# A change to a kernel

A Trainium2 kernel in Tile. Each change is traced through the code before it is run; then its result is given, and at the end why.

## The inputs

From the reference program:

~~~python
D_MODEL = 1024
BATCH = 1
SEQ = 512
DEPTH = 2
HEAD_DIM = 64
N_Q_HEADS = 8
N_KV_HEADS = 2
GQA_GROUP = N_Q_HEADS // N_KV_HEADS
WINDOW = 128
ROPE_THETA = 10000.0
RET_HEADS = 4
RET_QK_DIM = 128
RET_V_DIM = 2 * RET_QK_DIM
RET_CHUNK = 128
RET_THETA = 10000.0
D_FF = 4 * D_MODEL
EPS = 1e-6
ATT_Q = N_Q_HEADS * HEAD_DIM
ATT_KV = N_KV_HEADS * HEAD_DIM
RET_QK = RET_HEADS * RET_QK_DIM
RET_V = RET_HEADS * RET_V_DIM
SPLIT_SIZES = (ATT_Q, ATT_KV, ATT_KV, RET_QK, RET_QK, RET_V, RET_V, D_MODEL, D_MODEL)
W_IN = sum(SPLIT_SIZES)
SPLIT_POINTS = tuple(int(v) for v in np.cumsum(SPLIT_SIZES)[:-1])
GRID_W = 64
CTX_LEN = 256
D_MIX = D_MODEL
D_MLSTM = D_MIX // 2
D_NA = D_MIX - D_MLSTM
H_MLSTM = D_MLSTM // HEAD_DIM
H_NA = D_NA // HEAD_DIM
N_GATE = 4 * H_MLSTM
D_IN = 4 * D_MLSTM + 3 * D_NA + N_GATE
MLSTM_CHUNK = 64
NA_ROWS_MAX = 8
NA_COLS = 16
D_FF_2 = 4 * D_MODEL
N_MOD = 6
ROPE_BASE = 10000.0
F_BIAS_LO = 3.0
F_BIAS_HI = 6.0
_drawn_inputs = setup_inputs
def setup_inputs(seed=0):
    out = dict(first_inputs(seed))
    for name, value in second_inputs(seed + 1).items():
        if name != "x":
            out[name + "_2"] = value
    return out
def setup_inputs(seed=0):
    import zlib
    import numpy as np
    out = dict(_drawn_inputs(seed))
    spreads = {}
    factors = {'sinks': 6.938,
     'norm1_g_2': 5.777,
     'mlstm_norm_g_2': 8.0,
     'rpb_2': 8.0,
     'norm2_g_2': 4.381,
     'final_g_2': 2.844}
    for name, (base, spread) in spreads.items():
        noise = np.random.default_rng([zlib.crc32(name.encode()), seed]).standard_normal(out[name].shape)
        drawn = base * np.exp(spread * noise) if base else spread * noise
        out[name] = jnp.asarray(drawn.astype(out[name].dtype))
    for name, factor in factors.items():
        out[name] = (out[name] * factor).astype(out[name].dtype)
    return out
~~~

## The kernel

This version passes the check below. Parts that the changes do not touch are left out, as marked.

~~~python
import itertools
import numpy as np
import concourse.bass as bass
from concourse import mybir
F32 = mybir.dt.float32
F32R = mybir.dt.float32r
AF = mybir.ActivationFunctionType
ALU = mybir.AluOpType
AX = mybir.AxisListType
PSUM = bass.MemoryType.PSUM
NEG = -1.0e30
EPS = 1e-6
T = 512
D = 1024
KT = 8
NU = 53
FF = 4096
Z_IN = 6912
def host_constants():
    c = {}
    c["c_id"] = np.eye(128, dtype=np.float32)
    pos = np.arange(T, dtype=np.float64)
# ... lines 23 to 61 left out
    def win(lo, kc):
        return np.where((kc >= lo) & (kc <= lo + 15), 0.0, NEG)
    def patch(c0, w):
        return np.tile(np.arange(c0, c0 + w), 8)[None]
# ... lines 66 to 71 left out
def lay_out(a):
    r = np.pad(np.asarray(a), ((0, 0), (0, 0), (0, 0), (8, 8)))
    return np.ascontiguousarray(r[:, :, ::-1, ::-1])
def woven(main, nmain, side, nside):
    j = 0
    for i, _ in enumerate(main):
        while side is not None and j * nmain < (i + 1) * nside:
            j += 1
            if next(side, StopIteration) is StopIteration:
                side = None
        yield
    if side is not None:
        yield from side
def weave(main, nmain, side, nside):
    run(woven(main, nmain, side, nside))
def run(*gens):
    for g in gens:
        for _ in g:
            pass
def staged(n, *stages):
    for i in range(n + len(stages) - 1):
        for d in reversed(range(len(stages))):
            if 0 <= i - d < n:
                stages[d](i - d)
        yield
def chain(*gens):
    for g in gens:
        yield from g
class Net:
    def __init__(self, tc, A, out):
        self.tc = tc
        self.nc = tc.nc
        self.A = A
        self.out = out
        self.n = 0
        self.marks = None
    def mark(self, label):
        if self.marks is not None:
            self.marks.append((self.nc.next_id(), label))
    def nm(self, base):
        self.n += 1
        return f"{base}_{self.n}"
    def pool(self, name, bufs=1, space=None):
        if space is None:
            return self.tc.tile_pool(name=name, bufs=bufs)
        return self.tc.tile_pool(name=name, bufs=bufs, space=space)
    def t(self, pool, shape, dt=F32, tag=None, bufs=None):
        tag = tag or self.nm("t")
        kw = {} if bufs is None else {"bufs": bufs}
        return pool.tile(shape, dt, name=self.nm(tag), tag=tag, **kw)
    def u(self, n=T, dt=F32):
        return self.t(self.up, [128, T], dt, "u")[:, :n]
    def ps(self, tag):
        return self.t(self.pp[tag], [128, 512], F32, tag)
    def packed(self, n):
        while True:
            if n == T:
                yield self.u()
            else:
                two = self.u()
                yield two[:, 0:n]
                yield two[:, n : 2 * n]
    def pair(self, n):
        if n == T:
            return self.u(T, F32R), self.u(T, F32R)
        t = self.u(T, F32R)
        return t[:, 0:n], t[:, n : 2 * n]
    def split(self, src, n=T, into=None):
        nc = self.nc
        hi, lo = into or self.pair(n)
        nc.scalar.activation(hi, src, AF.Copy)
        nc.vector.tensor_tensor(lo, src, hi.bitcast(F32), op=ALU.subtract)
        return hi, lo
    def scaled_split(self, src, g):
        nc = self.nc
        hi, lo = self.pair(T)
        nc.scalar.activation(hi, src, AF.Copy, scale=g)
        nc.vector.scalar_tensor_tensor(lo, src, g, hi.bitcast(F32), op0=ALU.mult, op1=ALU.subtract)
        return hi, lo
    def w_load(self, ap, kt, cols):
        st = self.t(self.wp, [128, 2048], F32, "wst", 2)
        v = st[:, : kt * cols].rearrange("p (k c) -> p k c", k=kt)
        self.nc.sync.dma_start(out=v, in_=ap.rearrange("(k p) c -> p k c", p=128))
        return v
    def w_split(self, v, kt, cols):
        nc = self.nc
        hi = self.t(self.wp, [128, 1024], F32R, "whi", 3)
        lo = self.t(self.wp, [128, 1024], F32R, "wlo", 3)
        h = hi[:, : kt * cols].rearrange("p (k c) -> p k c", k=kt)
        l = lo[:, : kt * cols].rearrange("p (k c) -> p k c", k=kt)
        nc.scalar.activation(h, v, AF.Copy)
        nc.vector.tensor_tensor(l, v, h.bitcast(F32), op=ALU.subtract)
        return h, l
    def w_tiles(self, ap, kt):
        C = ap.shape[1]
        per = 2048 // (kt * 128)
        for c0 in range(0, C, per * 128):
            n = min(per * 128, C - c0)
            v = self.w_load(ap[:, c0 : c0 + n], kt, n)
            for j in range(0, n, 128):
                yield self.w_split(v[:, :, j : j + 128], kt, 128)
    def mm3(self, ps, wh, wl, xh, xl, first, last):
        mm = self.nc.tensor.matmul
        mm(out=ps, lhsT=wh, rhs=xh, start=first, stop=False)
        mm(out=ps, lhsT=wh, rhs=xl, start=False, stop=False)
        mm(out=ps, lhsT=wl, rhs=xh, start=False, stop=last)
    def gemm_t(self, w, xs, n, kt, order=None):
        wh, wl = w
        ps = self.ps("g")[:, :n]
        order = list(order or range(kt))
        for k in order:
            self.mm3(ps, wh[:, k], wl[:, k], xs[k][0], xs[k][1], k == order[0], k == order[-1])
        return ps
    def products(self, ap, xs, n, kt, sink, order=None):
        for i, w in enumerate(self.w_tiles(ap, kt)):
            sink(i, self.gemm_t(w, xs, n, kt, order))
            yield
# ... lines 189 to 207 left out
    def sq_acc(self, acc, src, first, n=T):
        nc = self.nc
        if first:
            nc.scalar.activation(acc, src, AF.Square)
        else:
            s = self.u(n)
            nc.scalar.activation(s, src, AF.Square)
            nc.vector.tensor_tensor(acc, acc, s, op=ALU.add)
    def rstd_cols(self, col, v, n):
        nc = self.nc
        sh = list(col.shape)
        m, s, y = [self.t(self.sp, [128, 16], F32, f"rs{i}", 2)[:, : sh[1]] for i in range(3)]
        nc.vector.tensor_scalar(m, v, 1.0 / n, EPS, op0=ALU.mult, op1=ALU.add)
        nc.scalar.activation(s, m, AF.Sqrt)
        nc.vector.reciprocal(s, s)
        nc.vector.tensor_tensor(y, s, s, op=ALU.mult)
        nc.vector.tensor_tensor(y, y, m, op=ALU.mult)
        nc.vector.tensor_scalar(y, y, -0.5, 1.5, op0=ALU.mult, op1=ALU.add)
        nc.vector.tensor_tensor(col, s, y, op=ALU.mult)
    def tok_sums(self, ps, accs, nb):
        mm = self.nc.tensor.matmul
        for b in range(nb):
            for i, a in enumerate(accs):
                mm(out=ps[:, b : b + 1], lhsT=a[:, b * 128 : (b + 1) * 128], rhs=self.ones[:, 0:1],
                   start=i == 0, stop=i == len(accs) - 1)
    def bcast(self, ps, col, nb):
        for b in range(nb):
            self.nc.tensor.matmul(out=ps[:, b * 128 : (b + 1) * 128],
                                  lhsT=col[:, b : b + 1].broadcast_to([128, 128]),
                                  rhs=self.ident, start=True, stop=True)
# ... lines 238 to 247 left out
            nc.vector.tensor_tensor(src, col, col, op=ALU.mult)
        pb = self.ps("t")
        self.bcast(pb, src, nb)
        row = self.u(n)
        nc.vector.tensor_copy(row, pb[:, :n])
        return col, row
    def transposes(self, srcs, n):
        for k in range(KT):
            ps = self.ps("g")
            for b in range(n // 128):
                self.nc.tensor.transpose(ps[:, b * 128 : (b + 1) * 128],
                                         srcs[b][k // 4][:, (k % 4) * 128 : (k % 4 + 1) * 128], self.ident)
            yield k, ps[:, :n]
    def load_tokens(self, ap, n):
        srcs = []
        for b in range(n // 128):
            srcs.append([self.u(), self.u()])
            for c in range(2):
                self.nc.sync.dma_start(out=srcs[b][c], in_=ap[b * 128 : (b + 1) * 128, c * T : (c + 1) * T])
        return srcs
    def get_x(self, d, n=T):
        src = self.packed(n)
        xs = []
        for k in range(KT):
            xs.append(next(src))
            self.nc.sync.dma_start(out=xs[k], in_=d[k])
        return xs
    def put_x(self, xs, d):
        for k in range(KT):
            self.nc.sync.dma_start(out=d[k], in_=xs[k])
    def swap_dma(self, dst, src, kind):
        dma = self.nc.sync.dma_start
        if kind == 0:
            for b in range(4):
                dma(out=dst[32 * b : 32 * b + 32], in_=src[32 * (b ^ 1) : 32 * (b ^ 1) + 32])
        else:
            dma(out=dst[0:128:2], in_=src[1:128:2])
            dma(out=dst[1:128:2], in_=src[0:128:2])
    def rotate(self, ps, cos, sin, kind):
        nc = self.nc
        z, zs = self.u(), self.u()
        nc.scalar.activation(z, ps, AF.Copy)
        self.swap_dma(zs, z, kind)
        nc.vector.tensor_tensor(z, z, cos, op=ALU.mult)
        nc.gpsimd.tensor_tensor(zs, zs, sin, op=ALU.mult)
        nc.vector.tensor_tensor(z, z, zs, op=ALU.add)
        return z
    def key_pairs(self, z, p0, n):
        nc = self.nc
        h2, l2 = self.pair(n)
        src = z[p0 : p0 + 64]
        nc.scalar.activation(h2[0:64], src, AF.Copy)
        nc.scalar.activation(h2[64:128], src, AF.Copy)
        same = h2[p0 : p0 + 64].bitcast(F32)
        nc.vector.tensor_tensor(l2[0:64], src, same, op=ALU.subtract)
        nc.vector.tensor_tensor(l2[64:128], src, same, op=ALU.subtract)
        return h2, l2
    def query_stack(self, z, p0, n, perm=None):
        nc = self.nc
        qs = self.u(n, F32R)
        o = 64 - p0
        src = z[p0 : p0 + 64]
        a, b = qs[p0 : p0 + 64], qs[o : o + 64]
        if perm is not None:
            src, a, b = perm(src, False), perm(a, True), perm(b, True)
        nc.scalar.activation(a, src, AF.Copy)
        nc.vector.tensor_tensor(b, src, a.bitcast(F32), op=ALU.subtract)
        return qs
    def consts(self):
        nc, A = self.nc, self.A
        cp = self.cp
        self.ident = self.t(cp, [128, 128])
        nc.sync.dma_start(out=self.ident, in_=A["c_id"])
        self.ones = self.t(cp, [128, 1])
        nc.gpsimd.memset(self.ones, 1.0)
    def attention(self, zq, zk, av, sink8, ao):
        nc = self.nc
        V = nc.vector
        mm = nc.tensor.matmul
        keys, qs, pairs, units = {}, {}, {}, {}
        def prep(p):
            if p % 2 == 0:
                keys[p // 2] = self.key_pairs(zk, 64 * (p // 2), T)
            qs[p] = [self.query_stack(zq[p], 64 * j, T) for j in range(2)]
        def scores(i):
            p, b = divmod(i, 4)
            if i == 0:
                prep(0)
            if b == 0:
                pairs[p] = [self.t(self.bp, [128, 4, 2], F32, tag, 3) for tag in ("mx", "den")]
            if b == 2 and p < 3:
                prep(p + 1)
            kh, kl = keys[p // 2]
            nb = 1 if b == 0 else 2
            nk = 128 * nb
            k0 = (b + 1 - nb) * 128
            S = self.ps("s").rearrange("p (j k) -> p j k", j=2)
            mx, den = pairs[p][:2]
            ss = self.u().rearrange("p (j k) -> p j k", j=2)
            nm = self.t(self.bp, [128, 2], F32, "nm", 3)
            for j in range(2):
                lq = qs[p][j][:, b * 128 : (b + 1) * 128]
                mm(out=S[:, j, :nk], lhsT=lq, rhs=kh[:, k0 : k0 + nk], start=True, stop=False)
                mm(out=S[:, j, :nk], lhsT=lq, rhs=kl[:, k0 : k0 + nk], start=False, stop=True)
            for j in range(2):
                V.tensor_tensor_reduce(ss[:, j, :nk], S[:, j, :nk], self.band[:, 256 - nk :], 1.0,
                                       sink8[:, 2 * p + j : 2 * p + j + 1], ALU.add, ALU.max, mx[:, b, j : j + 1])
            V.tensor_scalar(nm, mx[:, b], -0.125, None, op0=ALU.mult)
            for j in range(2):
                nc.scalar.activation(ss[:, j, :nk], ss[:, j, :nk], AF.Exp, bias=nm[:, j : j + 1], scale=0.125,
                                     accum_out=den[:, b, j : j + 1])
            units[i] = (nb, k0, ss)
        def turn(i):
            nb, k0, ss = units[i]
            pt = self.ps("t")
            for c in range(nb):
                for j in range(2):
                    nc.tensor.transpose(pt[:, (2 * c + j) * 128 : (2 * c + j + 1) * 128],
                                        ss[:, j, c * 128 : (c + 1) * 128], self.ident)
            P = self.u()
            if i % 2 == 0:
                nc.scalar.activation(P[:, : 256 * nb], pt[:, : 256 * nb], AF.Copy)
            else:
                V.tensor_copy(P[:, : 256 * nb], pt[:, : 256 * nb])
            units[i] = (nb, k0, P)
        def values(i):
            p, b = divmod(i, 4)
            nb, k0, P = units[i]
            if b == 0:
                pairs[p].append(self.na_pair())
            po = pairs[p][2]
            g = 64 * (p // 2)
            for j in range(2):
                for c in range(nb):
                    mm(out=po[:, b, j], lhsT=P[:, (2 * c + j) * 128 : (2 * c + j + 1) * 128],
                       rhs=av[:, k0 // 128 + c, g : g + 64], start=c == 0, stop=c == nb - 1)
            if b == 3:
                mx, den, _ = pairs[p]
                V.tensor_tensor(mx, sink8[:, 2 * p : 2 * p + 2].unsqueeze(1).broadcast_to([128, 4, 2]), mx, op=ALU.subtract)
                nc.scalar.activation(mx, mx, AF.Exp, scale=0.125)
                V.tensor_tensor(den, den, mx, op=ALU.add)
                pairs[p] = self.na_norm(po, den, 4)
        def finish(i):
            if i % 4 == 3:
                self.na_finish(pairs[i // 4], 4, None, ao)
        return staged(16, scores, turn, values, finish)
    def retention(self, h, q, k, v, gate, rt):
        nc = self.nc
        sm = []
        for jb in range(4):
            n = T - 128 * jb
            ps = self.ps("s")
            js = slice(128 * jb, 128 * jb + 128)
            self.mm3(ps[:, :n], k[0][:, js], k[1][:, js], q[0][:, 128 * jb :], q[1][:, 128 * jb :], True, True)
            s = self.u()
            nc.vector.tensor_tensor(s[:, :n], ps[:, :n], self.dec[:, h, :n], op=ALU.mult)
            sm.append(s)
        yield
        rs, sq = [], []
        for e in range(2):
            ps = self.ps("t")
            for jb in range(4):
                nc.tensor.matmul(out=ps[:, 128 * jb :], lhsT=v[:, jb, 128 * e : 128 * e + 128],
                                 rhs=sm[jb][:, : T - 128 * jb], start=jb == 0, stop=jb == 3)
            r, s = self.u(), self.u()
            nc.scalar.activation(r, ps, AF.Copy)
            nc.scalar.activation(s, ps, AF.Square)
            rs.append(r)
            sq.append(s)
            yield
        ps = self.ps("o")
        self.tok_sums(ps, sq, 4)
        col = self.t(self.sp, [128, 4], F32, "rc", 2)
        self.rstd_cols(col, ps[:, 0:4], 256)
        gt = gate()
        for e in range(2):
            nc.gpsimd.tensor_tensor(rs[e], rs[e], gt[e], op=ALU.mult)
        yield
        pb = self.ps("t")
        self.bcast(pb, col, 4)
        for e in range(2):
            nc.vector.tensor_tensor(rs[e], rs[e], pb, op=ALU.mult)
            rt.append(self.split(rs[e]))
        yield
    def silu_gate(self, ps, row):
        nc = self.nc
        z, s = self.u(), self.u()
        nc.vector.tensor_tensor(z, ps, row, op=ALU.mult)
        nc.scalar.activation(s, z, AF.Sigmoid)
        nc.gpsimd.tensor_tensor(z, z, s, op=ALU.mult)
        return z
    def sig_gate(self, ps, row):
        nc = self.nc
        z = self.u()
        nc.vector.tensor_tensor(z, ps, row, op=ALU.mult)
        nc.scalar.activation(z, z, AF.Sigmoid)
        return z
    def mlp(self, w1, w2, xs, n, done, parts=4):
        nc = self.nc
        F = FF // parts
        for q in range(parts):
            us = []
            def up(i, ps):
                r = self.u(n)
                nc.scalar.activation(r, ps, AF.Relu)
                nc.vector.tensor_tensor(r, r, ps, op=ALU.mult)
                us.append(self.split(r, n))
            yield from self.products(w1[:, q * F : (q + 1) * F], xs, n, KT, up)
            yield from self.products(w2[q * F : (q + 1) * F, :], us, n, F // 128, lambda m, ps: done(q, m, ps))
    def first_block(self):
        nc, A = self.nc, self.A
        with self.pool("b1") as self.bp:
            srcs = self.load_tokens(A["x"][0], T)
            self.consts()
            gm = self.gm = self.t(self.cp, [128, 5, KT])
            rows = self.u()
            for i, (nm, l) in enumerate((("g_mix", 0), ("g_mix", 1), ("g_mlp", 0), ("g_mlp", 1), ("g_final", None))):
                src = A[nm] if l is None else A[nm][l]
                nc.sync.dma_start(out=rows[8 * i : 8 * i + 8, 0:128], in_=src.rearrange("(k p) -> k p", p=128))
            ps = self.ps("t")
            nc.tensor.transpose(ps[:, 0:40], rows[0:40, 0:128], self.ident[0:40, 0:40])
            nc.vector.tensor_copy(gm, ps[:, 0:40].rearrange("p (i k) -> p i k", i=5))
            acc = self.u()
            xs, hs = [], []
            for k, ps in self.transposes(srcs, T):
                xs.append(self.u())
                nc.vector.tensor_copy(xs[k], ps)
                hs.append(self.scaled_split(xs[k], gm[:, 0, k : k + 1]))
                self.sq_acc(acc, xs[k], k == 0)
            self.put_x(xs, self.xd)
            self.band = self.t(self.bp, [128, 256])
            nc.sync.dma_start(out=self.band, in_=A["c_band"])
            self.dec = self.t(self.bp, [128, 4, T])
            nc.sync.dma_start(out=self.dec, in_=A["c_dec"])
            sink8 = self.t(self.bp, [128, 16])
            nc.sync.dma_start(out=sink8, in_=A["sinks"].rearrange("l h -> (l h)").unsqueeze(0).broadcast_to([128, 16]))
            nc.vector.tensor_scalar(sink8, sink8, 8.0, None, op0=ALU.mult)
            for l in range(2):
                xs, acc, hs = self.hybrid(l, acc, hs, gm, sink8[:, 8 * l : 8 * l + 8])
        return xs, acc
    def final_norm(self, xs, acc, hx):
        _, row = self.rms_end(acc)
        yield
        acc = self.u()
        for k in range(KT):
            self.nc.vector.scalar_tensor_tensor(xs[k], xs[k], self.gm[:, 4, k : k + 1], row, op0=ALU.mult, op1=ALU.mult)
            self.sq_acc(acc, xs[k], k == 0)
            yield
        yield from self.modulate(xs, acc, self.mods[0], 0, 0, T, hx)
        self.put_x(xs, self.xd)
    def hybrid(self, l, acc, hs, gm, sink8):
        nc, A = self.nc, self.A
        w_in = A["w_in"][l]
        self.mark(f"z{l}")
        col, row = self.rms_end(acc)
        rot = self.t(self.bp, [128, 4, T], F32, "rot", 1)
        nc.sync.dma_start(out=rot, in_=A["c_rot"])
        for i in range(2):
            nc.vector.tensor_tensor(rot[:, i], rot[:, i], row, op=ALU.mult)
        nc.gpsimd.tensor_tensor(rot[:, 2:4], rot[:, 2:4], row.unsqueeze(1).broadcast_to([128, 2, T]), op=ALU.mult)
        z = []
        run(self.products(w_in[:, 0:640], hs, T, KT, lambda i, ps: z.append(self.rotate(ps, rot[:, 0], rot[:, 1], 0))))
        av = self.t(self.bp, [128, 4, 128], F32, "av", 1)
        run(self.tok_products(w_in[:, 640:768], hs, 4,
                              lambda b, ps: nc.scalar.activation(av[:, b], ps, AF.Copy, scale=col[:, b : b + 1])))
        qk, vs = [], []
        def projections():
            for h in range(4):
                for o in (768, 1280):
                    yield from self.products(
                        w_in[:, o + 128 * h : o + 128 * h + 128], hs, T, KT,
                        lambda i, ps: qk.append(self.split(self.rotate(ps, rot[:, 2], rot[:, 3], 1))))
                v = self.t(self.bp, [128, 4, 256], F32, "rv", 4)
                vs.append(v)
                yield from self.tok_products(
                    w_in[:, 1792 + 256 * h : 2048 + 256 * h], hs, 4,
                    lambda b, ps: nc.scalar.activation(v[:, b], ps, AF.Copy, scale=col[:, b : b + 1]))
        ao = []
        self.mark(f"att{l}")
        weave(projections(), 24, self.attention(z[:4], z[4], av, sink8, ao), 19)
        self.mark(f"ret{l}")
        rt, gates, sg = [], [], []
        def ret_gates(h):
            return self.products(w_in[:, 2816 + 256 * h : 3072 + 256 * h], hs, T, KT,
                                 lambda i, ps: gates.append(self.silu_gate(ps, row)))
        def mix_gates(m):
            for o in (3840, 4864):
                yield from self.products(w_in[:, o + 128 * m : o + 128 * m + 256], hs, T, KT,
                                         lambda i, ps: sg.append(self.sig_gate(ps, row)))
        def ret(h):
            return self.retention(h, qk[2 * h], qk[2 * h + 1], vs[h], lambda: gates[2 * h : 2 * h + 2], rt)
        run(ret_gates(0))
        for h in range(3):
# ... lines 541 to 566 left out
        def add_mix(m, ps):
            nc.vector.tensor_tensor(xs[m], xs[m], ps, op=ALU.add)
            hs.append(self.scaled_split(xs[m], gm[:, 2 + l, m : m + 1]))
            self.sq_acc(acc, xs[m], m == 0)
# ... lines 571 to 575 left out
        def done(q, m, ps):
            t = self.u()
            nc.vector.tensor_tensor(t, ps, r2, op=ALU.mult)
            nc.vector.tensor_tensor(xs[m], xs[m], t, op=ALU.add)
            if q == 3:
                if l == 0:
                    nxt.append(self.scaled_split(xs[m], gm[:, 1, m : m + 1]))
                self.sq_acc(acc2, xs[m], m == 0)
# ... lines 584 to 590 left out
    def store_x(self, xs, dst):
        nc = self.nc
        for b in range(4):
            for c in range(2):
                o = self.u()
                ps = self.ps("g")
                for k in range(4):
                    nc.tensor.transpose(ps[:, k * 128 : (k + 1) * 128], xs[4 * c + k][:, b * 128 : (b + 1) * 128], self.ident)
                nc.vector.tensor_copy(o, ps)
                nc.sync.dma_start(out=dst[b * 128 : (b + 1) * 128, c * T : (c + 1) * T], in_=o)
# ... lines 601 to 655 left out
    def modulate(self, xs, acc, mod, which, c, n, hs):
        nc = self.nc
        _, row = self.rms_end(acc, n=n)
        sh = lambda k: mod[:, 24 * which + k, c : c + 1]
        sc = lambda k: mod[:, 24 * which + 8 + k, c : c + 1]
        if n != T:
            h = self.t(self.hp, [128, KT, 2, n], F32R, "hc", 1)
# ... lines 663 to 686 left out
    def gate_rows(self, ps, bias, n, m0, res):
        nc = self.nc
        nch = n // 128
        V = nc.vector
        row = lambda: self.u(n)[0:64]
        ig = row()
        V.tensor_scalar(ig, ps[0:64], bias[0:64], None, op0=ALU.add)
# ... lines 694 to 741 left out
        yield
        g = lambda ap: ap.rearrange("p (c t) -> p c t", t=128)
        mb = lambda i: pe[:, i, 0:nch].unsqueeze(2).broadcast_to([64, nch, 128])
        tmp = row()
        V.tensor_tensor(g(tmp), g(a), mb(0), op=ALU.add)
# ... lines 747 to 763 left out
    def gate_cols(self, rows, n):
        nc = self.nc
        V = nc.vector
# ... lines 767 to 785 left out
    def mlstm_states(self, km, vaug, gates, C, n, st):
        nc = self.nc
        V = nc.vector
# ... lines 789 to 822 left out
    def mlstm_out(self, km, qm, vaug, gates, n, st, so, ys):
        nc = self.nc
        V = nc.vector
        dr, cols, _, _ = gates
        St = st["St"]
        nch = n // 128
        g = lambda ap: ap.rearrange("p (c t) -> p c t", t=128)
        qw, Ws, Ss, Hs = {}, {}, {}, {}
        def weights(i):
# ... lines 832 to 843 left out
            W = Ws[i] = self.u(n)
# ... lines 845 to 849 left out
        def scores(i):
            p, j, d = i // 4, i // 2 % 2, i % 2
            p0 = 64 * j
            if d == 0:
                S = Ss[i] = self.ps("s")
                for c in range(nch):
                    cs = slice(128 * c, 128 * c + 128)
                    nc.tensor.matmul(out=S[:, cs], lhsT=km[p][p0 : p0 + 64, cs], rhs=qm[p][p0 : p0 + 64, cs], start=True, stop=True)
            V.scalar_tensor_tensor(Ws[i], Ss[i - d][:, :n], 0.125, Ws[i], op0=ALU.mult, op1=ALU.mult)
        def outs(i):
            p, j, d = i // 4, i // 2 % 2, i % 2
            h, p0 = 2 * p + j, 64 * j
            W = Ws.pop(i)
            o = self.ps("t")[:, : 65 * nch].rearrange("p (c e) -> p c e", e=65)
            for c in range(nch):
                cs = slice(128 * c, 128 * c + 128)
                nc.tensor.matmul(out=o[:, c], lhsT=W[:, cs], rhs=vaug[:, c, h], start=True, stop=False)
                nc.tensor.matmul(out=o[:, c], lhsT=qw[p][d][p0 : p0 + 64, cs], rhs=St[p0 : p0 + 64, p, d, c], start=False, stop=True)
            den = self.t(self.bp, [128, 4], F32, "mden", 3)[:, :nch]
            V.scalar_tensor_tensor(den, o[:, :, 64], -1.0, cols[:, 0:nch, 3, d, h], op0=ALU.mult, op1=ALU.max)
            V.tensor_tensor(den, den, o[:, :, 64], op=ALU.max)
            V.reciprocal(den, den)
            rb = den.unsqueeze(2).broadcast_to([128, nch, 64])
            if i % 4 == 0:
                Hs[p] = self.u(n)
            H = Hs[p].rearrange("p (c j e) -> p c j e", j=2, e=64)
            dst = H[:, :, j]
            if d == 0:
                V.tensor_tensor(dst, o[:, :, 0:64], rb, op=ALU.mult)
            else:
                tv = self.u(n)[:, : 64 * nch].rearrange("p (c e) -> p c e", e=64)
                V.tensor_tensor(tv, o[:, :, 0:64], rb, op=ALU.mult)
                V.tensor_tensor(dst, dst, tv, op=ALU.add)
            if i % 4 == 3:
                self.head_norm(Hs[p], p, so, n)
        def turn(i):
            if i % 4 != 3:
                return
            ps = self.ps("t")
            for c in range(nch):
                nc.tensor.transpose(ps[:, 128 * c : 128 * c + 128], Hs[i // 4][:, 128 * c : 128 * c + 128], self.ident)
            ys.append(self.split(ps[:, :n], n))
        return staged(16, weights, lambda i: None, scores, outs, lambda i: None, turn)
    def head_norm(self, H, p, so, n):
        nc = self.nc
        V = nc.vector
        nch = n // 128
        nh = 2 * nch
        hv = H.rearrange("p (h e) -> p h e", e=64)
        wide = lambda ap: ap.unsqueeze(2).broadcast_to([128, nh, 64])
        mu, var, rs = [self.t(self.bp, [128, 8], F32, tag, 2)[:, :nh] for tag in ("mu", "var", "hrs")]
        V.tensor_reduce(mu, hv, axis=AX.X, op=ALU.add)
        V.tensor_scalar(mu, mu, -1.0 / 64, None, op0=ALU.mult)
        V.tensor_tensor(hv, hv, wide(mu), op=ALU.add)
        sq = self.u(n)
        nc.scalar.activation(sq, H, AF.Square)
        V.tensor_reduce(var, sq.rearrange("p (h e) -> p h e", e=64), axis=AX.X, op=ALU.add)
        for c in range(nch):
            cs = slice(128 * c, 128 * c + 128)
            nc.gpsimd.tensor_tensor(H[:, cs], H[:, cs], so[c][:, 128 * p : 128 * p + 128], op=ALU.mult)
        self.rstd_cols(rs, var, 64)
        V.tensor_tensor(hv, hv, wide(rs), op=ALU.mult)
    def out_gate(self, w, hs, n, l, so):
        nc = self.nc
        mg = self.u()
        nc.sync.dma_start(out=mg, in_=self.A["mlstm_norm_g_2"][l].unsqueeze(0).broadcast_to([128, T]))
        so += [self.u() for _ in range(n // 128)]
        for c0 in range(0, T, 256):
            yield from self.tok_products(
                w[:, 1536 + c0 : 1792 + c0], hs, n // 128,
                lambda b, ps: nc.scalar.activation(so[b][:, c0 : c0 + 256], ps, AF.Sigmoid))
        for b in range(n // 128):
            nc.gpsimd.tensor_tensor(so[b], so[b], mg, op=ALU.mult)
    def proj(self, w, hs, n, res, scale=1.0):
        src = self.packed(n)
        def sink(i, ps):
            res.append(next(src))
            self.nc.scalar.activation(res[-1], ps, AF.Copy, scale=scale)
        return self.products(w, hs, n, KT, sink)
    def v_aug(self, w, hs, n, st):
        nc = self.nc
        nch = n // 128
        va = st["va"] = self.t(self.bp, [128, 4, 8, 65], F32, "va", 1)[:, :nch]
        nc.gpsimd.memset(va[:, :, :, 64:65], 1.0)
        for c0 in range(0, T, 256):
            yield from self.tok_products(
                w[:, c0 : c0 + 256], hs, nch,
                lambda b, ps: nc.scalar.activation(va[:, b, c0 // 64 : c0 // 64 + 4, 0:64],
                                                   ps.rearrange("p (h e) -> p h e", e=64), AF.Copy))
    def na_pair(self, tag="o"):
        return self.ps(tag).rearrange("p (b j e) -> p b j e", j=2, e=64)
    def na_norm(self, po, den, nb):
        V = self.nc.vector
        V.reciprocal(den[:, 0:nb], den[:, 0:nb])
        ot = self.u(128 * nb)
        V.tensor_tensor(ot.rearrange("p (b e) -> p b e", e=64), po[:, 0:nb].rearrange("p b j e -> p (b j) e"),
                        den[:, 0:nb].rearrange("p b j -> p (b j)").unsqueeze(2).broadcast_to([128, 2 * nb, 64]), op=ALU.mult)
        return ot
    def na_finish(self, ot, nb, perm, ys):
        nc = self.nc
        n = 128 * nb
        pt = self.ps("t")
        for b in range(nb):
            nc.tensor.transpose(pt[:, 128 * b : 128 * b + 128], ot[:, 128 * b : 128 * b + 128], self.ident)
        hi, lo = self.pair(n)
        src = pt[:, :n]
        a, b_, s = (hi, lo, src) if perm is None else (perm(hi, False), perm(lo, False), perm(src, True))
        nc.scalar.activation(a, s, AF.Copy)
        nc.vector.tensor_tensor(b_, s, a.bitcast(F32), op=ALU.subtract)
        ys.append((hi, lo))
    def na_ctx(self, zq, zk, vc, ys):
        nc = self.nc
        mm = nc.tensor.matmul
        heads, pairs, units = {}, {}, {}
        def prep(h):
            heads[h] = (self.key_pairs(zk[h // 2], 64 * (h % 2), 256), self.query_stack(zq[h // 2], 64 * (h % 2), 256))
        def scores(i):
            h, b = divmod(i, 2)
            if i == 0:
                prep(0)
            if b == 0 and h < 7:
                prep(h + 1)
            if i % 4 == 0:
                pairs[h // 2] = [self.t(self.bp, [128, 4, 2], F32, "nden", 3)]
            (kh, kl), qs = heads[h]
            S = self.ps("s")[:, 0:256]
            lq = qs[:, 128 * b : 128 * b + 128]
            mm(out=S, lhsT=lq, rhs=kh, start=True, stop=False)
            mm(out=S, lhsT=lq, rhs=kl, start=False, stop=True)
            mx = self.t(self.bp, [128, 2], F32, "nmx", 3)[:, 0:1]
            nc.vector.tensor_reduce(mx, S, axis=AX.X, op=ALU.max)
            nc.vector.tensor_scalar(mx, mx, -1.0, None, op0=ALU.mult)
            P = units[i] = self.u(256)
            nc.scalar.activation(P, S, AF.Exp, bias=mx, accum_out=pairs[h // 2][0][:, b, h % 2 : h % 2 + 1])
        def turn(i):
            P = units[i]
            pt = self.ps("t")
            for c in range(2):
                nc.tensor.transpose(pt[:, 128 * c : 128 * c + 128], P[:, 128 * c : 128 * c + 128], self.ident)
            PT = units[i] = self.u(256)
            nc.vector.tensor_copy(PT, pt[:, 0:256])
        def values(i):
            h, b = divmod(i, 2)
            p, j = h // 2, h % 2
            PT = units.pop(i)
            if i % 4 == 0:
                pairs[p].append(self.na_pair())
            den, po = pairs[p]
            for c in range(2):
                mm(out=po[:, b, j], lhsT=PT[:, 128 * c : 128 * c + 128], rhs=vc[c][:, 64 * h : 64 * h + 64],
                   start=c == 0, stop=c == 1)
            if i % 4 == 3:
                pairs[p] = self.na_norm(po, den, 2)
        def finish(i):
            if i % 4 == 3:
                self.na_finish(pairs[i // 4], 2, None, ys)
        return staged(16, scores, turn, values, finish)
    def bias_table(self, l, h):
        nc = self.nc
        raw = self.t(self.bp, [128, 8, 32], F32, "braw", 2)
        rp = self.A["rpb_pad"]
        for qr in range(8):
            off = rp[l, h, qr, 0:1].offset
            src = bass.AP(rp.tensor, off, [[1, 16], [47, 8], [1, 32]])
            nc.sync.dma_start(out=raw[16 * qr : 16 * qr + 16], in_=src)
        tb = self.t(self.bp, [128, 640], F32, "btab", 2)
        rv = raw[:, ::-1, ::-1]
        o = 0
        for c0, w in ((16, 16), (8, 8), (0, 16), (16, 16), (0, 16), (16, 8)):
            d = lambda ap: ap[:, o : o + 8 * w].rearrange("p (r c) -> p r c", r=8)
            nc.gpsimd.tensor_tensor(d(tb), rv[:, :, c0 : c0 + w], d(self.win), op=ALU.add)
            o += 8 * w
        return tb
    def na_x(self, l, zq, zk, V, zkc, vc, ys):
        nc = self.nc
        mm = nc.tensor.matmul
        grid = lambda ap: ap.rearrange("p (r c) -> p r c", c=64)
        def perm(ap, out):
            if out:
                return ap.rearrange("p (b r c) -> p r b c", b=4, r=8)
            return ap.rearrange("p (r b c) -> p r b c", r=8, b=4)
        blocks = [(0, [(0, 8, 16), (3, 0, 8)]), (192, [(0, 8, 16), (1, 24, 16)]),
                  (192, [(1, 24, 16), (2, 40, 16)]), (448, [(2, 40, 16), (3, 56, 8)])]
        heads, pairs, units = {}, {}, {}
        def prep(h):
            p, p0 = h // 2, 64 * (h % 2)
            heads[h] = (self.key_pairs(zk[p], p0, T), self.key_pairs(zkc[p], p0, 256),
                        self.query_stack(zq[p], p0, T, perm), self.bias_table(l, h))
        def scores(i):
            h, b = divmod(i, 4)
            o, pieces = blocks[b]
            if i == 0:
                prep(0)
            if b == 1 and h < 7:
                prep(h + 1)
            if i % 8 == 0:
                pairs[h // 2] = [self.t(self.bp, [128, 4, 2], F32, "nden", 3)]
            (kh, kl), (ch, cl), qs, tb = heads[h]
            S = self.ps("s")
            lq = qs[:, 128 * b : 128 * b + 128]
            mm(out=S[:, 0:256], lhsT=lq, rhs=ch, start=True, stop=False)
            mm(out=S[:, 0:256], lhsT=lq, rhs=cl, start=False, stop=True)
            mx = self.t(self.bp, [128, 2], F32, "nmx", 3)
            nc.vector.tensor_reduce(mx[:, 0:1], S[:, 0:256], axis=AX.X, op=ALU.max)
            c1 = 256 + 8 * sum(w for _, _, w in pieces)
            if c1 == 512:
                c0 = pieces[0][1]
                view = lambda ap: grid(ap)[:, :, c0 : c0 + 32].rearrange("p r (j c) -> p j r c", j=2)
                mm(out=S[:, 256:512], lhsT=lq, rhs=view(kh), start=True, stop=False)
                mm(out=S[:, 256:512], lhsT=lq, rhs=view(kl), start=False, stop=True)
            else:
                q0 = 256
                for (_, c0, w) in pieces:
                    out = S[:, q0 : q0 + 8 * w]
                    mm(out=out, lhsT=lq, rhs=grid(kh)[:, :, c0 : c0 + w], start=True, stop=False)
                    mm(out=out, lhsT=lq, rhs=grid(kl)[:, :, c0 : c0 + w], start=False, stop=True)
                    q0 += 8 * w
            nc.vector.tensor_tensor_reduce(S[:, 256:c1], S[:, 256:c1], tb[:, o : o + c1 - 256], 1.0, mx[:, 0:1],
                                           ALU.add, ALU.max, mx[:, 1:2])
            nc.vector.tensor_scalar(mx[:, 1:2], mx[:, 1:2], -1.0, None, op0=ALU.mult)
            P = units[i] = self.u()
            nc.scalar.activation(P[:, :c1], S[:, :c1], AF.Exp, bias=mx[:, 1:2], accum_out=pairs[h // 2][0][:, b, h % 2 : h % 2 + 1])
        def rows(b):
            return (slice(0, 64), slice(0, 128), slice(0, 128), slice(64, 128))[b]
        def turn(i):
            b = i % 4
            P = units[i]
            ks = rows(b)
            pt = self.ps("t")
            for c in range(3):
                nc.tensor.transpose(pt[:, 128 * c : 128 * c + 128], P[:, 128 * c : 128 * c + 128], self.ident)
            PT = units[i] = self.u()
            if b in (1, 2):
                nc.tensor.transpose(pt[:, 384:512], P[:, 384:512], self.ident)
            else:
                mm(out=pt[ks, 384:512], lhsT=P[:, 384:448], rhs=self.ident, start=True, stop=True)
            nc.scalar.activation(PT[:, 0:192], pt[:, 0:192], AF.Copy)
            nc.vector.tensor_copy(PT[:, 192:384], pt[:, 192:384])
            nc.vector.tensor_copy(PT[ks, 384:512], pt[ks, 384:512])
        def values(i):
            h, b = divmod(i, 4)
            p = h // 2
            PT = units.pop(i)
            if i % 8 == 0:
                pairs[p].append(self.na_pair())
            den, po = pairs[p]
            out = po[:, b, h % 2]
            hs = slice(64 * h, 64 * h + 64)
            ks = rows(b)
            (v0, _, _), (v1, _, _) = blocks[b][1]
            mm(out=out, lhsT=PT[:, 0:128], rhs=vc[0][:, hs], start=True, stop=False)
            mm(out=out, lhsT=PT[:, 128:256], rhs=vc[1][:, hs], start=False, stop=False)
            mm(out=out, lhsT=PT[:, 256:384], rhs=V[v0][:, hs], start=False, stop=False)
            mm(out=out, lhsT=PT[ks, 384:512], rhs=V[v1][ks, hs], start=False, stop=True)
            if i % 8 == 7:
                pairs[p] = self.na_norm(po, den, 4)
        def finish(i):
            if i % 8 == 7:
                self.na_finish(pairs[i // 8], 4, perm, ys)
        return staged(32, scores, turn, values, finish)
    def na_values(self, w, hs, V):
        nc = self.nc
        zs = []
        def sink(i, ps):
            z = self.u()
            g = ps.rearrange("p (r c) -> p r c", c=64)
            nc.scalar.activation(z[:, 0:384].rearrange("p (b r c) -> p r b c", b=3, r=8),
                                 g[:, :, 8:56].rearrange("p r (b c) -> p r b c", c=16), AF.Copy)
            nc.vector.tensor_copy(z[:, 384:448].rearrange("p (r c) -> p r c", r=8), g[:, :, 0:8])
            nc.vector.tensor_copy(z[:, 448:512].rearrange("p (r c) -> p r c", r=8), g[:, :, 56:64])
            zs.append(z)
        yield from self.products(w, hs, T, KT, sink)
        for b in range(4):
            ps = self.ps("t")
            for i in range(4):
                nc.tensor.transpose(ps[:, 128 * i : 128 * i + 128], zs[i][:, 128 * b : 128 * b + 128], self.ident)
            V.append(self.u())
            nc.scalar.activation(V[b], ps, AF.Copy)
    def tok_values(self, w, hs, v):
        nc = self.nc
        v += [self.u() for _ in range(2)]
        for c0 in range(0, T, 256):
            yield from self.tok_products(w[:, c0 : c0 + 256], hs, 2,
                                         lambda b, ps: nc.scalar.activation(v[b][:, c0 : c0 + 256], ps, AF.Copy))
    def na_proj(self, l, hs, n, s, need_out=True):
        w = self.A["w_in_2"][l]
        s["k"], s["v"], s["q"] = [], [], []
        yield from self.proj(w[:, 2560:3072], hs, n, s["k"])
        if n == T:
            yield from self.na_values(w[:, 3072:3584], hs, s["v"])
        else:
            yield from self.tok_values(w[:, 3072:3584], hs, s["v"])
        if need_out:
            yield from self.proj(w[:, 2048:2560], hs, n, s["q"], 0.125)
    def ml_proj(self, l, hs, n, s, m0, need_out=True):
        nc, A = self.nc, self.A
        w = A["w_in_2"][l]
        gw, bias = self.gate_weights(w, l)
        ps = self.gemm_t(gw, hs, n, KT)
        rows = []
        gates = self.gate_rows(ps, bias, n, m0, rows)
        next(gates)
        yield
        if n == T:
            rope = [self.u(), self.u()]
            for i in range(2):
                nc.sync.dma_start(out=rope[i], in_=A["c_axial"][:, i])
        for nm, c0 in (("km", 512), ("qm", 0)):
            s[nm] = []
            if nm == "qm" and not need_out:
                continue
            if n == T:
                g = self.products(w[:, c0 : c0 + 512], hs, n, KT,
                                  lambda i, ps: s[nm].append(self.rotate(ps, rope[0], rope[1], 0)))
            else:
                g = self.proj(w[:, c0 : c0 + 512], hs, n, s[nm])
            if nm == "km":
                yield from woven(chain(g, self.v_aug(w[:, 1024:1536], hs, n, s)), 3, gates, 3)
                s["gates"] = self.gate_cols(rows, n)
            else:
                yield from g
    def ml_run(self, s, n, st, so=None, ys=None):
        m0C = st.get("C")
        yield from self.mlstm_states(s["km"], s["va"], s["gates"], m0C, n, st)
        if ys is not None:
            yield from self.mlstm_out(s["km"], s["qm"], s["va"], s["gates"], n, st, so, ys)
    def mix_out(self, l, xs, ys, mod, c, n):
        V = self.nc.vector
        acc = self.u(n)
        def add(m, ps):
            V.scalar_tensor_tensor(xs[m], ps, mod[:, 16 + m, c : c + 1], xs[m], op0=ALU.mult, op1=ALU.add)
            self.sq_acc(acc, xs[m], m == 0, n)
        return acc, self.products(self.A["w_out_2"][l], ys, n, KT, add, [4, 5, 6, 7, 0, 1, 2, 3])
    def mlp2(self, l, xs, hs, mod, c, n, acc, parts):
        V = self.nc.vector
        def done(q, m, ps):
            V.scalar_tensor_tensor(xs[m], ps, mod[:, 40 + m, c : c + 1], xs[m], op0=ALU.mult, op1=ALU.add)
            if q == parts - 1:
                self.sq_acc(acc, xs[m], m == 0, n)
        return self.mlp(self.A["w_mlp1_2"][l], self.A["w_mlp2_2"][l], hs, n, done, parts)
    def ctx_start(self):
        nc = self.nc
        self.cacc = self.u(256)
        src = self.packed(256)
        xc = []
        for k, ps in self.transposes(self.load_tokens(self.A["ctx_2"][0], 256), 256):
            xc.append(next(src))
            nc.vector.tensor_copy(xc[k], ps)
            self.sq_acc(self.cacc, xc[k], k == 0, 256)
        yield
        self.put_x(xc, self.cd)
        self.hc = []
        yield from self.modulate(xc, self.cacc, self.mods[0], 0, 1, 256, self.hc)
    def second_block(self, xs, acc):
        C = 256
        with self.pool("b2") as self.bp:
            self.tri = self.const_load("c_tri", [128, 2, 128])
            self.win = self.const_load("c_win", [128, 640])
            mods = self.mods
            hc = self.hc
            sc, stc, sx = {}, {}, {}
            ym, yn, so = [], [], []
            w = self.A["w_in_2"]
            self.mark("ctxna0")
            hx = []
            weave(self.na_proj(0, hc, C, sc), 12, self.final_norm(xs, acc, hx), 18)
            weave(chain(self.ml_proj(0, hc, C, sc, None), self.out_gate(w[0], hc, C, 0, so)), 17,
                  self.na_ctx(sc["q"], sc["k"], sc["v"], yn), 19)
            self.mark("xna0")
            weave(self.na_proj(0, hx, T, sx), 12, self.ml_run(sc, C, stc, so, ym), 25)
            xc = self.get_x(self.cd, C)
            cacc, g = self.mix_out(0, xc, ym + yn, mods[0], 1, C)
            run(g)
            self.mark("xnab0")
            ym, yn, so = [], [], []
            weave(chain(self.ml_proj(0, hx, T, sx, stc["m"]), self.out_gate(w[0], hx, T, 0, so)), 25,
                  self.na_x(0, sx["q"], sx["k"], sx["v"], sc["k"], sc["v"], yn), 35)
            self.mark("xml0")
            hc = []
            run(self.modulate(xc, cacc, mods[0], 1, 1, C, hc))
            cacc = self.u(C)
            cm = self.mlp2(0, xc, hc, mods[0], 1, C, cacc, 8)
            weave(itertools.islice(cm, 84), 84, self.ml_run(sx, T, stc, so, ym), 29)
            self.mark("xout0")
            xs, hx, g = self.mix_in(0, ym + yn)
            weave(cm, 44, g, 9)
            self.mark("xmlp0")
            hc = []
            xacc = self.u()
            weave(self.mlp2(0, xs, hx, mods[0], 0, T, xacc, 4), 64, self.modulate(xc, cacc, mods[1], 0, 1, C, hc), 9)
            self.mark("ctx1")
            sc, stc, sx = {}, {}, {}
            ym, yn, so = [], [], []
            hx = []
            weave(chain(self.na_proj(1, hc, C, sc, False), self.ml_proj(1, hc, C, sc, None, False)), 8,
                  self.modulate(xs, xacc, mods[1], 0, 0, T, hx), 9)
            self.put_x(xs, self.xd)
            self.mark("xna1")
            weave(self.na_proj(1, hx, T, sx), 12, self.ml_run(sc, C, stc), 4)
            self.mark("xnab1")
            na = self.na_x(1, sx["q"], sx["k"], sx["v"], sc["k"], sc["v"], yn)
            weave(self.ml_proj(1, hx, T, sx, stc["m"]), 17, itertools.islice(na, 20), 20)
            self.mark("xml1")
            weave(self.ml_run(sx, T, stc, so, ym), 29, woven(na, 5, self.out_gate(w[1], hx, T, 1, so), 8), 15)
            self.mark("xout1")
# ... lines 1255 to 1265 left out
    def mix_in(self, l, ys):
        xs = self.get_x(self.xd)
        acc, g = self.mix_out(l, xs, ys, self.mods[l], 0, T)
        run(g)
        hx = []
        return xs, hx, self.modulate(xs, acc, self.mods[l], 1, 0, T, hx)
    def const_load(self, nm, sh):
        t = self.t(self.bp, sh)
        self.nc.sync.dma_start(out=t, in_=self.A[nm])
        return t
    def build(self):
        P = self.pool
        with P("cc") as self.cp, P("ww") as self.wp, P("hh") as self.hp, P("ss") as self.sp, P("uu", NU) as self.up, \
                P("dd", 1, bass.MemoryType.DRAM) as self.dp, \
                P("pg", 3, PSUM) as pg, P("ps", 2, PSUM) as ps, P("pt", 2, PSUM) as pt, P("po", 1, PSUM) as po:
            self.pp = {"g": pg, "s": ps, "t": pt, "o": po}
            self.xd = [self.t(self.dp, [128, T]) for _ in range(KT)]
            self.cd = [self.t(self.dp, [128, 256]) for _ in range(KT)]
            self.second_block(*self.first_block())
def kernel(**inputs):
# ... lines 1286 to 1293 left out
    for name, a in given.items():
        arrays[f"in_{name}"] = a
        aps[name] = nc.dram_tensor(f"in_{name}", a.shape, mybir.dt.from_np(a.dtype), kind="ExternalInput").ap()
    out = nc.dram_tensor("out_0", (1, T, D), F32, kind="ExternalOutput").ap()
# ... lines 1298 to 1302 left out
~~~

## The check

Each version is built for the chip and then run in the instruction-level simulator with its race detector on. The run must end, and the outputs must be finite and agree with the reference within bounds. A version can fail by a data race, a semaphore race, a deadlock, NaN or inf, wrong values, a read of memory that it has not written, or a refusal by the build. The simulator fills memory that was never written with NaN and refuses most reads of bytes that still belong to an earlier tile. Tile gives a tile its slot at its first write; tiles of one tag take their slots in the order in which the code first writes them, while other ready work may be reordered; a deadlock over slots is found when the kernel is built.

## Change 1, to the kernel above

~~~diff
--- before.py
+++ after.py
@@ -1106,7 +1106,7 @@
         def finish(i):
             if i % 8 == 7:
                 self.na_finish(pairs[i // 8], 4, perm, ys)
-        return staged(32, scores, turn, values, finish)
+        return staged(32, scores, lambda i: None, turn, lambda i: None, values, finish)
     def na_values(self, w, hs, V):
         nc = self.nc
         zs = []
~~~

### Trace

1. The diff has one hunk, the `staged` call at the end of `na_x`. It inserts an empty stage after `scores` and another after `turn`. Depths become scores 0, turn 2, values 4, finish 5, against 0, 1, 2, 3. The generator's yields rise from 32+3=35 to 32+5=37. Touched in timing only: tag `u` (P, PT, `ot`, the `ys` pairs), PSUM tags `s`, `t`, `o`, and `nden`. No index, shape or operand changes.

2. `stages[d](i - d)` runs deepest first under `0 <= i - d < n`. Trip 0: scores(0). Trip 2: turn(0), then scores(2). Trip 4: values(0), turn(2), scores(4). Trip 20: finish(15), values(16), turn(18), scores(20). Trip 36: finish(31). Each unit still runs in the order scores, turn, values, finish, and the empty lambda accepts its argument.

3. Does a dictionary entry get replaced too early? `units[i]` is set to P by scores, to PT by turn(i), and popped by values(i); keys are per unit. `pairs[p]` is created at trip 8p. Its `[0]` is last used by scores at trip 8p+7, and it becomes `ot` in values(8p+7) at trip 8p+11. finish(8p+7) reads it at trip 8p+12. `append` occurs at trip 8p+4, after creation. This closes.

4. `nden` has 3 buffers: pair p lives over trips 8p to 8p+11, so pairs p and p+1 overlap for four trips. Two are live. `nmx`, `braw` and `btab` belong to `scores` and `prep`, whose trips do not move.

5. PSUM: `S` is born and last read inside scores; `pt` inside turn or finish. `po` (tag `o`, one bank) is written from values(8p) and read by `na_norm` in values(8p+7); values(8p+8) follows in the next trip. The PSUM page says that a `first_mm` clears bits over the bank; each `po` column group finishes its four matmuls inside one values call, so the lag opens no second accumulation group.

6. Are the callers' fixed counts a fault? Layer 0 passes 35: `woven` stops at j=35 in its loop, then `yield from side` runs the last two trips. Layer 1 takes 20 through `islice`, then `woven(na, 5, ..., 8)` consumes na as main until exhausted. The outer 15 again leaves a tail that `yield from side` runs. Hence `yn` has all four entries before `ym + yn`. `out_gate` keeps its pace of 8 per 5 na trips, so the first write of `so` stays where it was relative to `head_norm`.

7. Slots of `u` (53) are the serious question. After trip s the old pipeline holds PT(s-1) and P(s). The new one holds PT(s-3), PT(s-2), P(s-1), P(s), two more. Take layer 0 at its last `qm` projection, trips 0 to 22 traced. Taking hx as 16 (`modulate` is partly left out): hx 16, xc and cacc 5, V 4, vc 2, last k and q 2, yn 4, zkc 1, heads 5 and 6 eight, units 4, rope 2, km 4, qm 4, zs 1: 57 plus the gate rows, whose number is left out. In plain code order that exceeds 53.

8. That sum is not yet a deadlock, because later work that needs no new `u` slot may run ahead. The old count there is already 55. scores(23)'s matmuls need only an `s` bank and free head 5's four tiles. values(19) and values(20) need only the current `po` and free two PT. The transposes of turn(21) and turn(22) need only `t` banks and free two P. That leaves 49 plus the unseen rows, the same floor as before.

9. Where does the drain stall? At a pair boundary values(8p+8) needs `po`, which waits on `ot`, a `u` tile. Then one extra PT can stay. Yet `yn` grows two trips later, returning space at those moments. Near the end (last `out_gate` block, trips 0 to 33) the new holding is PT(30) and PT(31) against one `ot`. Layer 1 has no xc or cacc in this phase.

10. Data order: P is written by Exp before its transposes, PT by its copies before values, with Tile placing the waits. In columns 384:512, rows of PT outside `ks` are neither written nor read, as `rows(b)` serves both.

11. Weighing: indices, banks and tails close. The riskiest access is the first write of a `u` tile with two extra units in flight, closed by `values`, whose matmuls release PT without another `u` slot. A slot deadlock at build remains the one possible fault, given the unseen rows. The forecast is a pass.

Verdict before the run: it passes the check (chance of passing: 80 in 100).

### Result

The version failed with a data race.

~~~text
PsumBankConflict: PSUM bank conflict (core 0): PE WRITE(o_2954_16106) and the earlier PE WRITE(o_2954_16106) both use PSUM bank 7, partitions 0-31, and nothing orders them: the earlier instruction is PE instruction #9742 and engine PE is only synchronized with PE instructions through #9736. PSUM collision: two Tensor Engine matmuls from different row tiles (stationary operands at SBUF partitions 64 and 0, tiling mode 64x128) write the same PSUM bank quadrant (partitions 0-127 and 0-127) without ordering. The PE array runs different row tiles of one tiling mode concurrently; on trn2 this is NRT error 1004 (PSUM_COLLISION) at 4 or more fp32 columns per matmul and silently wrong sums at 1-2 columns.
Prior Instruction I-16278 :  PE Matmult wait:S[DVE_49]>=1740 out=[dt.float32@o_2954_16106_set+384:[[512, 128], [1, 64]]] in=[dt.float32@u_2711_14755_set+32896:[[512, 64], [1, 64]], dt.float32@u_2968_16179_set+33152:[[512, 64], [1, 128]]] start_tensor_calc=False stop_tensor_calc=True tile_size=(64, 128) tile_position=(64, 0) 
Current Instruction I-16330 :  PE Matmult wait:S[DVE_49]>=1747 out=[dt.float32@o_2954_16106_set+64:[[512, 128], [1, 64]]] in=[dt.float32@u_2711_14755_set+192:[[512, 64], [1, 64]], dt.float32@u_2980_16259_set+384:[[512, 64], [1, 128]]] start_tensor_calc=False stop_tensor_calc=True tile_size=(64, 128) tile_position=(0, 0) 
~~~

## Trying a fix

The message pairs two last matmuls of `values` in one `po` bank. The prior writes +384 (b=3, even head) with `PT[64:128]`, tile (64, 0). The current writes +64 (b=0, odd head) with `PT[0:64]`, tile (0, 0). These are units 8p+3 and 8p+4. Formerly trip 8p+5 ran values(8p+3) before turn(8p+4), so waiting for the latter's PT copy also covered the former. With the second empty stage, turn(8p+4) runs in trip 8p+6, values(8p+3) in 8p+7: the DVE wait >=1747 reaches only PE #9736, not #9742. A repair can order the row tiles or avoid using both. Removing the stage would undo the lag; padding b=0 with zeros to 128 rows keeps it and leaves only one half-height row tile in `po`.

~~~diff
--- before.py
+++ after.py
@@ -1087,4 +1087,6 @@
             nc.vector.tensor_copy(PT[:, 192:384], pt[:, 192:384])
             nc.vector.tensor_copy(PT[ks, 384:512], pt[ks, 384:512])
+            if b == 0:
+                nc.gpsimd.memset(PT[64:128, 384:512], 0.0)
         def values(i):
             h, b = divmod(i, 4)
@@ -1096,5 +1098,5 @@
             out = po[:, b, h % 2]
             hs = slice(64 * h, 64 * h + 64)
-            ks = rows(b)
+            ks = slice(64, 128) if b == 3 else slice(0, 128)
             (v0, _, _), (v1, _, _) = blocks[b][1]
             mm(out=out, lhsT=PT[:, 0:128], rhs=vc[0][:, hs], start=True, stop=False)
~~~

Only b=3 keeps a 64-row matmul, always at row 64, so `po` no longer receives two row tiles of one mode. For b=0 rows 64 to 127 of PT are zeros, and `V[3]` is written in all partitions, so the added terms are zero. The memset follows PT's first writes and takes no new slot. The remaining risks are a changed schedule and a second fault, likely only in left-out lines, that the first one hid. Chance of passing: 88 in 100.

The patched version passed the check.

The run confirms that the six-stage `na_x` builds and passes once b=0 uses 128 rows; the patched version was not run on a chip. The patch cures the fault and keeps the whole lag, giving up only the half-height matmul at b=0 for a memset per head. "Removing the stage would undo the lag" is too strong: without the second empty stage, the extra trip before `turn` would remain.

## Why change 1 failed

The deciding rule comes from the message and the Trainium skill's PSUM page: matmuls from different row tiles of one tiling mode must not write one PSUM bank quadrant unordered. Before the change the order was a by-product: `values` waits for vector copies, which wait for transposes issued after the previous unit's matmuls.

Chip harm is unclear. The message and the PSUM page expect a collision, but three full-array matmuls of `values(8p+4)` precede its half-array one, and the TensorE page says matmuls start and complete in program order. Whether this separates the two writes was not tried on a chip.

The trace in hindsight. Step 5 stopped short: "each `po` column group finishes its four matmuls inside one values call, so the lag opens no second accumulation group". That sentence is true, but it tests only `first_mm` clearing and does not ask whether the writes of different `values` calls to the one bank are ordered. The row tiles were not examined, though the PSUM page warns of them.

Step 10 quoted `rows(b)` but used it only for unwritten rows, leaving PT's wait at "Tile placing the waits" without asking which PE instructions that wait vouches for. The slices in `rows(b)` and the depths in step 1 were enough to ask it.

Step 11's "indices, banks and tails close" was therefore false for the `po` bank, a slot deadlock was not "the one possible fault", and the step named the wrong riskiest access. The `u` slot deadlock it kept open did not occur: the patched version keeps both empty stages, with their two extra units in flight, and passed.

To carry over. When a change alters the lag between pipeline stages, list matmuls that write one PSUM bank quadrant from different row tiles of one tiling mode, and check that an explicit drain on PE stands between them, or that a semaphore wait on PE after the earlier one, and no later than the later one's own wait, still traces back to the earlier matmul or to a matmul or transpose issued after it.
